# A change to a kernel

A Trainium2 kernel in Tile for eight cores. Each change is traced through the code before it is run; then its result is given, and at the end why.

## The inputs

From the reference program:

~~~python
D_MODEL = 2048
BATCH = 1
SEQ = 256
DEPTH = 2
RET_HEAD_DIM = 256
RET_HEADS = (D_MODEL // 2) // RET_HEAD_DIM
RET_WIDTH = RET_HEADS * RET_HEAD_DIM
RET_CHUNK = 128
POOL_WINDOWS = (2, 4, 8, 16)
POOL_WIDTH = D_MODEL - RET_WIDTH
POOL_GROUP = POOL_WIDTH // len(POOL_WINDOWS)
EVEN_IN = 4 * RET_WIDTH + POOL_WIDTH
ATTN_HEAD_DIM = 64
ATTN_Q_HEADS = D_MODEL // ATTN_HEAD_DIM
ATTN_KV_HEADS = ATTN_Q_HEADS // 8
ATTN_GROUP = ATTN_Q_HEADS // ATTN_KV_HEADS
ATTN_Q_WIDTH = ATTN_Q_HEADS * ATTN_HEAD_DIM
ATTN_KV_WIDTH = ATTN_KV_HEADS * ATTN_HEAD_DIM
ODD_IN = ATTN_Q_WIDTH + 2 * ATTN_KV_WIDTH
WINDOW = 128
ATTN_BLOCK = 128
D_FF = 5632
CONV_WIDTH = 3
N_EVEN = (DEPTH + 1) // 2
N_ODD = DEPTH // 2
DEEPNORM_ALPHA = (2 * DEPTH) ** 0.25
DEEPNORM_BETA = (8 * DEPTH) ** -0.25
LN_EPS = 1e-5
kernel_name = 'hybrid_retention_pool_swa_sink_convffn'
_drawn_inputs = setup_float32
def setup_float32(seed: int = 0) -> dict:
    key = jax.random.key(0)
    ks = jax.random.split(key, 16)
    def nrm(k, shape, scale):
        return jax.random.normal(k, shape, jnp.float32) * scale
    return {
        'x': nrm(ks[0], (BATCH, SEQ, D_MODEL), 1.0),
        'ln_gain': 1.0 + nrm(ks[1], (DEPTH, 2, D_MODEL), 0.02),
        'ln_bias': nrm(ks[2], (DEPTH, 2, D_MODEL), 0.02),
        'even_w_in': nrm(ks[3], (N_EVEN, D_MODEL, EVEN_IN), D_MODEL ** -0.5),
        'pool_w': nrm(ks[4], (N_EVEN, len(POOL_WINDOWS), POOL_GROUP, POOL_GROUP), POOL_GROUP ** -0.5),
        'pool_scale': 1.0 + nrm(ks[5], (N_EVEN, POOL_WIDTH), 0.1),
        'even_w_out': nrm(ks[6], (N_EVEN, D_MODEL, D_MODEL), DEEPNORM_BETA * D_MODEL ** -0.5),
        'attn_w_qkv': nrm(ks[7], (N_ODD, D_MODEL, ODD_IN), D_MODEL ** -0.5),
        'attn_b_qkv': nrm(ks[8], (N_ODD, ODD_IN), 0.02),
        'attn_sinks': nrm(ks[9], (N_ODD, ATTN_Q_HEADS), 0.5),
        'attn_w_out': nrm(ks[10], (N_ODD, ATTN_Q_WIDTH, D_MODEL), DEEPNORM_BETA * ATTN_Q_WIDTH ** -0.5),
        'ffn_w_in': nrm(ks[11], (DEPTH, D_MODEL, 2 * D_FF), D_MODEL ** -0.5),
        'ffn_conv_w': nrm(ks[12], (DEPTH, CONV_WIDTH, 2 * D_FF), CONV_WIDTH ** -0.5),
        'ffn_conv_b': nrm(ks[13], (DEPTH, 2 * D_FF), 0.02),
        'ffn_w_out': nrm(ks[14], (DEPTH, D_FF, D_MODEL), DEEPNORM_BETA * D_FF ** -0.5),
    }
def setup_float32(seed=0):
    import zlib
    import numpy as np
    out = dict(_drawn_inputs(seed))
    spreads = {}
    factors = {'attn_b_qkv': 8.0, 'attn_sinks': 5.103, 'ffn_conv_b': 6.075}
    for name, (base, spread) in spreads.items():
        noise = np.random.default_rng([zlib.crc32(name.encode()), seed]).standard_normal(out[name].shape)
        drawn = base * np.exp(spread * noise) if base else spread * noise
        out[name] = jnp.asarray(drawn.astype(out[name].dtype))
    for name, factor in factors.items():
        out[name] = (out[name] * factor).astype(out[name].dtype)
    return out
def setup_inputs():
    return {k: jnp.asarray(v).astype(jnp.bfloat16) for k, v in setup_float32(0).items()}
~~~

## The kernel

This version passes the check below.

~~~python
import math
import numpy as np
import ml_dtypes
import concourse.bass as bass
from concourse import mybir
from concourse.libnrt import (
    TRN2_NUM_CORES_PER_NODE,
    PhysicalAddress,
    get_dma_mask_from_physical,
    logical_to_physical_core_id,
)
from concourse.kernels.custom_comms.operand import DstId, remote_transfer
BF = mybir.dt.bfloat16
F32 = mybir.dt.float32
ALU = mybir.AluOpType
AF = mybir.ActivationFunctionType
AX = mybir.AxisListType
D = 2048
S = 256
KB = D // 128
ALPHA = float((2 * 2) ** 0.25)
EPS = 1e-5
FF = 5632
FC = FF // 8
NCH = 2
N = S // NCH
NG = N + 2
IN_FLIGHT = 1100 * 1024
ALLC = ("core_a", "core_b", "hbm")
PAIR = ("core_a", "core_b")
def input_shard_spec():
    return {
        "ln_gain": (None, None, ALLC),
        "ln_bias": (None, None, ALLC),
        "even_w_in": (None, "hbm", None),
        "pool_w": (None, PAIR, None, "hbm"),
        "pool_scale": (None, ALLC),
        "attn_sinks": (None, ALLC),
        "attn_w_out": (None, ALLC, None),
        "ffn_w_out": (None, ALLC, None),
    }
def _tables():
    j = np.arange(128)[:, None].astype(np.float64)
    i = np.arange(128)[None, :].astype(np.float64)
    dec = np.zeros((4, 128, 256))
    pool = np.zeros((4, 128, 384))
    for h in range(4):
        lg = math.log1p(-(2.0 ** (-5.0 - h)))
        sc = 256.0 ** -0.5
        dec[h, :, :128] = np.where(i >= j, np.exp(lg * np.maximum(i - j, 0)), 0.0) * sc
        dec[h, :, 128:] = np.exp(lg * (128 + i - j)) * sc
        w = (2, 4, 8, 16)[h]
        t = np.arange(256)[None, :]
        s = np.arange(256)[:, None]
        p = ((s <= t) & (s > t - w)) / np.minimum(t + 1, w) - (s == t)
        pool[h, :, :256] = p[:128]
        pool[h, :, 256:] = p[128:, 128:]
    slopes = (2.0 ** (-8.0 / 32)) ** np.arange(1, 33)
    slo = np.broadcast_to(slopes.reshape(8, 1, 4), (8, 128, 4)).astype(np.float32)
    hi = slo.astype(ml_dtypes.bfloat16).astype(np.float32)
    slo = np.concatenate([hi, slo - hi], axis=2)
    qi = np.arange(128)[:, None]
    kj = np.arange(256)[None, :]
    delta = 128 + qi - kj
    nd = np.where((delta >= 0) & (delta < 128), -delta, -1e30)
    return (
        dec.astype(np.float32),
        pool.astype(ml_dtypes.bfloat16),
        np.ascontiguousarray(slo).astype(np.float32),
        nd.astype(ml_dtypes.bfloat16),
        np.eye(128).astype(ml_dtypes.bfloat16),
    )
def _pair_plan():
    plans = []
    for slot in (0, 1):
        phys = [logical_to_physical_core_id(lg, slot, trn_type="TRN2") for lg in range(TRN2_NUM_CORES_PER_NODE)]
        to = {}
        for lg, ps in enumerate(phys):
            pd = phys[lg ^ 1]
            to[ps] = (pd, get_dma_mask_from_physical(ps, pd))
        plans.append(to)
    return plans
def kernel(tc, ins, outs):
    nc = tc.nc
    out = outs[0]
    G = [list(range(8))]
    dec_np, pool_np, slo_np, nd_np, id_np = _tables()
    dec_d = nc.inline_tensor(dec_np, name="dec_t")
    pool_d = nc.inline_tensor(pool_np, name="pool_t")
    slo_d = nc.inline_tensor(slo_np, name="slo_t")
    nd_d = nc.inline_tensor(nd_np, name="nd_t")
    id_d = nc.inline_tensor(id_np, name="id_t")
    ET = mybir.EngineType
    with (
        tc.sbuf_pool(name="const", bufs=1) as cp,
        tc.sbuf_pool(name="win", bufs=4) as wip,
        tc.sbuf_pool(name="win1", bufs=2) as wip1,
        tc.sbuf_pool(name="win2", bufs=2) as wip2,
        tc.sbuf_pool(name="wout", bufs=8) as wop,
        tc.sbuf_pool(name="act", bufs=1) as ap_,
        tc.sbuf_pool(name="tmp", bufs=2) as tp,
        tc.sbuf_pool(name="tmp1", bufs=1) as tp1,
        tc.sbuf_pool(name="tmp3", bufs=3) as tp3,
        tc.psum_pool(name="ps", bufs=5) as pp,
        tc.psum_pool(name="ps2", bufs=2) as pp2,
        tc.psum_pool(name="ps3", bufs=1) as pp3,
    ):
        flight = []
        def wait_for(d, name, reason):
            tc.add_manual_dep(d.ins, name,
                              mybir.DependencyInfo(mybir.DependencyClass.Sync, mybir.DependencyReason.DATA), reason=reason)
        def ld(out, in_, limit=IN_FLIGHT):
            d = nc.sync.dma_start(out=out, in_=in_)
            size = 2 * math.prod(out.shape)
            left = limit - size
            for prev, n in reversed(flight):
                if left < n:
                    wait_for(d, prev, "few loads in flight")
                    break
                left -= n
            flight.append((d.ins.name, size))
            return d
        queue = []
        def later(out, in_):
            queue.append((out, in_))
        def pump(size=None, after=None, limit=IN_FLIGHT):
            while queue and (size is None or size > 0):
                o, i = queue.pop(0)
                d = ld(o, i, limit)
                if after is not None:
                    wait_for(d, after.ins.name, "behind an exchange")
                    after = None
                if size is not None:
                    size -= 2 * math.prod(o.shape)
        ident = cp.tile([128, 128], BF, name="ident")
        ld(out=ident[:], in_=id_d[:, :])
        pid = nc.sync.partition_id()
        pair = pid // 2
        half = pid % 2
        krows = lambda a: a.rearrange("(k p) c -> p k c", p=128)
        xin_t = wop.tile([128, D], BF, name="wout")
        xin = [xin_t[:, c * 1024:(c + 1) * 1024] for c in range(NCH)]
        for c in range(NCH):
            ld(out=xin[c], in_=ins["x"][0, c * N:(c + 1) * N, bass.ds(half * 1024, 1024)])
        ewin = ins["even_w_in"]
        win0 = []
        for g, ks in enumerate(((0, 2, 4), (4, 8))):
            t = wip1.tile([128, 8192], BF, name="win1") if g == 0 else wip2.tile([128, 7168], BF, name="win2")
            tv = t[:, 0:5120].rearrange("p (k c) -> p k c", k=4)
            for k, e in zip(ks, ks[1:]):
                rows = slice(k * 128, e * 128)
                for b in range(5):
                    ld(out=tv[:, k - 4 * g:e - 4 * g, b * 256:(b + 1) * 256],
                       in_=krows(ewin[0, rows, bass.ds(b * 1024 + pair * 256, 256)]))
            win0 += [tv[:, k, :] for k in range(4)]
        dec = cp.tile([128, 256], F32, name="dec")
        ld(out=dec[:], in_=dec_d[bass.ds(pair, 1), :, :].rearrange("o p f -> (o p) f"))
        pmat = cp.tile([128, 384], BF, name="pmat")
        ld(out=pmat[:], in_=pool_d[bass.ds(pair, 1), :, :].rearrange("o p f -> (o p) f"))
        pw = cp.tile([128, 2, 128], BF, name="pw")
        ld(out=pw[:], in_=krows(ins["pool_w"][0, 0, :, :]))
        psc_b = cp.tile([128, 1], BF, name="psc_b")
        ld(out=psc_b[:], in_=ins["pool_scale"][0, :].rearrange("(p b) -> p b", b=1))
        ewo = ins["even_w_out"]
        wout0 = []
        for k in range(2):
            t = wop.tile([128, D], BF, name="wout")
            later(out=t[:], in_=ewo[0, bass.ds(k * 1024 + pid * 128, 128), :])
            wout0.append(t[:])
        snd_t = ap_.tile([128, NCH, 8, 2 * N], BF, name="snd")
        snd = [snd_t[:, c] for c in range(NCH)]
        PW = 1280
        snd_f = snd_t[:].rearrange("p c r f -> p (c r f)")
        psnd = snd_f[:, 0:2 * PW].rearrange("p (c f) -> p c f", c=2)
        xo_in = snd_f[:, 2 * PW:2 * PW + NCH * 256].rearrange("p (c f) -> p c f", c=NCH)
        later(out=xo_in, in_=ins["x"][0, :, bass.ds(pid * 256, 256)].rearrange("(c p) f -> p c f", p=N))
        slo = cp.tile([128, 8], F32, name="slo")
        later(out=slo[:], in_=slo_d[bass.ds(pid, 1), :, :].rearrange("o p f -> (o p) f"))
        nd = cp.tile([128, 256], BF, name="nd")
        later(out=nd[:], in_=nd_d[:, :])
        lng_b = cp.tile([128, 2, 4, 2], BF, name="lng_b")
        for gi, nm in enumerate(("ln_gain", "ln_bias")):
            later(out=lng_b[:, gi, :, :], in_=ins[nm][:, :, :].rearrange("l s (b p) -> p (l s) b", p=128))
        def load_conv(l):
            t = cp.tile([8, FC], BF, name=f"cwr{l}")
            for b in range(2):
                later(out=t[b * 4:b * 4 + 3, :], in_=ins["ffn_conv_w"][l, :, bass.ds(b * FF + pid * FC, FC)])
                later(out=t[b * 4 + 3:b * 4 + 4, :], in_=ins["ffn_conv_b"][l:l + 1, bass.ds(b * FF + pid * FC, FC)])
            return t
        def load_ffn_in(l):
            fw = ins["ffn_w_in"]
            cwr = load_conv(l)
            win = []
            for g, (c0, n, kk) in enumerate(((0, 256, 4), (256, 448, 2))):
                if g == 0:
                    ts = [wip.tile([128, 4096], BF, name="win") for b in range(2)]
                else:
                    ts = [wip1.tile([128, 8192], BF, name="win1"), wip2.tile([128, 7168], BF, name="win2")]
                tv = [t[:].rearrange("p (k c) -> p k c", k=KB) for t in ts]
                for b in range(2):
                    for k in range(0, KB, kk):
                        later(out=tv[b][:, k:k + kk, 0:n],
                              in_=krows(fw[l, k * 128:(k + kk) * 128, bass.ds(b * FF + pid * FC + c0, n)]))
                win.append(tv)
            return win, cwr
        def load_ffn_out(l):
            wo = []
            for k in range(6):
                n = 128 if k < 5 else 64
                t = wop.tile([128, D], BF, name="wout")
                for h in range(2):
                    later(out=t[0:n, h * 1024:(h + 1) * 1024],
                       in_=ins["ffn_w_out"][l, k * 128:k * 128 + n, h * 1024:(h + 1) * 1024])
                wo.append(t[:])
            return wo
        ffn0 = load_ffn_in(0)
        wo0 = load_ffn_out(0)
        n_ffn0 = len(queue)
        wq = cp.tile([128, KB, 384], BF, name="wq")
        qw = ins["attn_w_qkv"]
        for k in range(0, KB, 4):
            later(out=wq[:, k:k + 4, 0:256], in_=krows(qw[0, k * 128:(k + 4) * 128, bass.ds(pid * 256, 256)]))
            later(out=wq[:, k:k + 4, 256:320], in_=krows(qw[0, k * 128:(k + 4) * 128, bass.ds(2048 + pair * 64, 64)]))
            later(out=wq[:, k:k + 4, 320:384], in_=krows(qw[0, k * 128:(k + 4) * 128, bass.ds(2304 + pair * 64, 64)]))
        bq = cp.tile([128, 3], BF, name="bq")
        bqi = ins["attn_b_qkv"]
        later(out=bq[:, 0:2], in_=bqi[0, bass.ds(pid * 256, 256)].rearrange("(b p) -> p b", p=128))
        for hh in range(2):
            later(out=bq[hh * 64:hh * 64 + 64, 2:3],
               in_=bqi[0, bass.ds(2048 + hh * 256 + pair * 64, 64)].rearrange("(p i) -> p i", i=1))
        snk_b = cp.tile([128, 4], BF, name="snk_b")
        later(out=snk_b[:], in_=ins["attn_sinks"][0:1, :].broadcast_to((128, 4)))
        wao = []
        for k in range(2):
            t = wop.tile([128, D], BF, name="wout")
            later(out=t[:], in_=ins["attn_w_out"][0, k * 128:(k + 1) * 128, :])
            wao.append(t[:])
        ones = cp.tile([128, 128], BF, name="ones")
        identf = cp.tile([128, 128], F32, name="identf")
        nhalf = cp.tile([128, 1], F32, name="nhalf")
        lng = cp.tile([128, 2, 4, 2], F32, name="lng")
        psc = cp.tile([128, 1], F32, name="psc")
        nsnk = cp.tile([128, 4], F32, name="nsnk")
        diag = cp.tile([128, 8, 128], BF, name="diag")
        bqf = cp.tile([128, 3], F32, name="bqf")
        snk = cp.tile([128, 4], F32, name="snk")
        cwf = cp.tile([128, 4, 11], F32, name="cwf")
        dummy = cp.tile([128, 1], F32, name="dummy")
        rs = [ap_.tile([128, 8, 2 * N], BF, name=f"rs{c}") for c in range(NCH)]
        ag = [ap_.tile([128, 8, 2, NG], BF, name=f"ag{c}") for c in range(NCH)]
        zs = [ap_.tile([128, 2, NG], BF, name=f"zs{c}") for c in range(NCH)]
        RM = [ap_.tile([128, 2, N], F32, name=f"RM{c}") for c in range(NCH)]
        base = [ap_.tile([128, N], BF, name=f"base{c}") for c in range(NCH)]
        corr = ap_.tile([128, 12, N], BF, name="corr")
        halo = ap_.tile([128, 6, 2, 2], BF, name="halo")
        sr = [ap_.tile([128, 8, 2], F32, name=f"sr{c}") for c in range(NCH)]
        prcv = [ap_.tile([128, PW], BF, name=f"prcv{c}") for c in range(NCH)]
        xo = [ap_.tile([128, 2, N], BF, name=f"xo{c}") for c in range(NCH)]
        mm = nc.tensor.matmul
        pst = pp3.tile([128, 512], F32, name="pst")
        def warm(n):
            for _ in range(2 * n):
                mm(pst[:, 384:512], ones[:], ones[:], start=True, stop=True)
        def acc():
            return pp.tile([128, 512], F32, name="acc")
        def table(func):
            nc.scalar.activation(dummy[:], nhalf[:], func)
        with (
            tc.collective(
                replica_groups=G,
                shared_outs=[t[:] for t in rs] + [t[:] for t in ag] + [t[:] for t in sr] + [t[:] for t in prcv],
                sems=4 * NCH * 3 + NCH,
            ) as cc,
            tc.manual_schedule(engines={ET.PE, ET.DVE, ET.Activation, ET.Pool}),
        ):
            sems = list(cc.sems)
            nc.vector.memset(ones[:], 1.0)
            warm(18)
            nc.vector.memset(nhalf[:], -0.5)
            for c in range(NCH):
                nc.gpsimd.memset(base[c][:], 0.0)
            nc.gpsimd.memset(corr[:], 0.0)
            table(AF.Silu)
            nc.gpsimd.tensor_copy(identf[:], ident[:])
            def xk(c, kb):
                return ag[c][:, kb // 2, kb % 2, :]
            xT = [ag[c][:].rearrange("p r b n -> p (r b) n")[:, :, 0:N] for c in range(NCH)]
            for c in range(NCH):
                for g4 in range(2):
                    pt = pp2.tile([128, 4, N], BF, name="tr")
                    for q in range(4):
                        kb = g4 * 4 + q
                        nc.tensor.transpose(pt[:, q, :], xin[c][:, kb * 128:(kb + 1) * 128], ident[:])
                    eng = nc.vector.tensor_copy if g4 % 2 == 0 else nc.scalar.copy
                    eng(xT[c][:, g4 * 4:g4 * 4 + 4, :], pt[:])
                    warm(4)
            pqk = [acc() for _ in range(NCH)]
            pvg = [acc() for _ in range(NCH)]
            pu = acc()
            for k in range(KB // 2):
                for c in range(NCH):
                    for m in range(4):
                        mm(pqk[c][:, m * N:(m + 1) * N], win0[k][:, m * 128:(m + 1) * 128], xT[c][:, k, :],
                           start=(k == 0 and m == 0), stop=(k == KB // 2 - 1), skip_group_check=True)
                    mm(pvg[c][:], xT[c][:, k, :], win0[k][:, 512:1024], start=(k == 0), stop=(k == KB // 2 - 1))
                    mm(pu[:, c * 256:(c + 1) * 256], xT[c][:, k, :], win0[k][:, 1024:1280],
                       start=(k == 0 and c == 0), stop=(k == KB // 2 - 1), skip_group_check=True)
            ffn1 = load_ffn_in(1)
            warm(24)
            pump(800 * 1024)
            hs, last = [], {}
            for c in range(NCH):
                nc.scalar.copy(psnd[:, c, 0:512], pqk[c][:])
                nc.vector.tensor_copy(psnd[:, c, 512:1024], pvg[c][:])
                last["p2p"] = nc.scalar.copy(psnd[:, c, 1024:1280], pu[:, c * 256:(c + 1) * 256])
            pump(2200 * 1024, after=last["p2p"])
            plans = _pair_plan()
            for c in range(NCH):
                psem = sems[4 * NCH * 3 + c]
                for arm in tc.SwitchCoreId(
                    [ET.Pool], n=TRN2_NUM_CORES_PER_NODE if plans[0] == plans[1] else 4 * TRN2_NUM_CORES_PER_NODE
                ):
                    pd, mask = plans[arm.node_id_4 & 1][arm.pa.phys]
                    pa_ = PhysicalAddress.from_phys(pd)
                    cc.remote_dma_fused([remote_transfer(
                        dst_ids=[DstId(rid=pa_.rid, pnc=pa_.pnc)], dma_engine_mask=mask,
                        remote_sem=psem.sem, src=psnd[:, c, :], dst=prcv[c][:])])
                cc.wait_inc(psem, 16, acquire=[prcv[c][:]])
            for c in range(NCH):
                h = prcv[c]
                nc.vector.tensor_add(h[:], psnd[:, c, :], h[:])
                hs.append(h)
            sg = []
            for c in range(NCH):
                t = ap_.tile([128, 256], BF, name=f"sg{c}")
                nc.scalar.activation(t[:], hs[c][:, 768:1024], AF.Silu)
                sg.append(t)
            table(AF.Gelu)
            nc.gpsimd.tensor_copy(psc[:], psc_b[:])
            own = nc.tensor.partition_id()
            own = (own % 2) * 128
            def residual_in(c):
                pt = pp2.tile([128, 4, N], BF, name="tr")
                for b in range(2):
                    nc.tensor.transpose(pt[:, b, :], xo_in[:, c, b * 128:(b + 1) * 128], ident[:])
                nc.vector.tensor_copy(xo[c][:], pt[:, 0:2, :])
            def out_proj(c, ys, ws):
                for g4 in range(4):
                    po = acc()
                    for q in range(4):
                        m = g4 * 4 + q
                        for i, (y, w) in enumerate(zip(ys, ws)):
                            kk = y.shape[0]
                            mm(po[:, q * N:(q + 1) * N], w[0:kk, m * 128:(m + 1) * 128], y,
                               start=(i == 0), stop=(i == len(ys) - 1))
                    eng = nc.vector.tensor_copy if g4 % 2 == 0 else nc.scalar.copy
                    last["out"] = eng(snd[c][:, 2 * g4:2 * g4 + 2, :].rearrange("p a b -> p (a b)"), po[:])
                    yield
            def exchange_ln(si, c, pe_sum):
                s0, s1, s2 = sems[(si * NCH + c) * 3:(si * NCH + c) * 3 + 3]
                inc = cc.remote_dma_broadcast_einops(rs[c][:], snd[c][:], remote_sem=s0,
                                                     rearrange="R p S f -> S p R f")
                cc.wait_inc(s0, inc, acquire=[rs[c][:]])
                if si < 3:
                    nc.gpsimd.tensor_copy(zs[c][:, :, N:NG].rearrange("p b g -> p g b"), lng_b[:, :, si, :])
                yield
                if pe_sum:
                    pz = acc()
                    for r in range(8):
                        mm(pz[:, 0:2 * N], ident[:], rs[c][:, r, :], start=(r == 0), stop=(r == 7))
                    total = pz[:, 0:2 * N]
                else:
                    a1 = tp1.tile([128, 4, 2 * N], BF, name="a1")
                    nc.vector.tensor_add(a1[:], rs[c][:, 0:4, :], rs[c][:, 4:8, :])
                    a2 = tp1.tile([128, 2, 2 * N], BF, name="a2")
                    nc.vector.tensor_add(a2[:], a1[:, 0:2, :], a1[:, 2:4, :])
                    a3 = tp.tile([128, 2 * N], BF, name="a3")
                    nc.vector.tensor_add(a3[:], a2[:, 0, :], a2[:, 1, :])
                    total = a3[:]
                z = tp.tile([128, 2, N], BF, name="z")
                nc.vector.scalar_tensor_tensor(z[:].rearrange("p a b -> p (a b)"),
                                               xo[c][:].rearrange("p a b -> p (a b)"), ALPHA, total,
                                               ALU.mult, ALU.add)
                if si < 3:
                    nc.scalar.mul(zs[c][:, 0, 0:N], z[:, 0, :], lng[:, 0, si, 0:1])
                    last["z"] = nc.vector.tensor_scalar(zs[c][:, 1, 0:N], z[:, 1, :], lng[:, 0, si, 1:2], None, ALU.mult)
                    inc = cc.remote_dma_broadcast_einops(
                        ag[c][:].rearrange("p r b n -> p r (b n)"), zs[c][:].rearrange("p b n -> p (b n)"),
                        remote_sem=s2, repeat="R p f -> S p R f")
                    cc.wait_inc(s2, inc, acquire=[ag[c][:]])
                zq = tp.tile([128, 2, N], BF, name="zq")
                nc.scalar.activation(zq[:], z[:], AF.Square)
                yield
                for j, src in enumerate((z, zq)):
                    for b in range(2):
                        mm(pst[:, j:j + 1], src[:, b, :], ones[:, 0:1], start=(b == 0), stop=(b == 1))
                row = tp.tile([128, 2], F32, name="row")
                nc.scalar.mul(row[:], pst[:, 0:2], 1.0 / D)
                inc = cc.remote_dma_broadcast_einops(sr[c][:], row[:], remote_sem=s1, repeat="R p f -> S p R f")
                cc.wait_inc(s1, inc, acquire=[sr[c][:]])
                yield
                sm = tp.tile([128, 2], F32, name="sm")
                nc.vector.tensor_reduce(sm[:], sr[c][:].rearrange("p r f -> p f r"), AX.X, ALU.add)
                nv = tp.tile([128, 1], F32, name="nv")
                nc.vector.scalar_tensor_tensor(nv[:], sm[:, 0:1], sm[:, 0:1], sm[:, 1:2], ALU.mult, ALU.subtract)
                ve = tp.tile([128, 1], F32, name="ve")
                nc.vector.tensor_scalar(ve[:], nv[:], -1.0, EPS, ALU.mult, ALU.add)
                rm = tp.tile([128, 4], F32, name="rm")
                nc.gpsimd.tensor_tensor(rm[:, 0:1], ve[:], nhalf[:], ALU.pow)
                nc.vector.tensor_scalar(rm[:, 2:3], sm[:, 0:1], -1.0, None, ALU.mult)
                nc.vector.tensor_mul(rm[:, 3:4], ve[:], rm[:, 0:1])
                nc.vector.tensor_mul(rm[:, 1:2], rm[:, 2:3], rm[:, 0:1])
                yield
                if si < 3:
                    mm(pst[0:2, 256:384], rm[:, 2:4], identf[:], start=True, stop=True)
                for j in range(2):
                    mm(pst[:, j * N:(j + 1) * N], rm[:, j:j + 1].broadcast_to((128, 128)), identf[:], start=True, stop=True)
                bc = lambda t, j: t[:, j * N:(j + 1) * N].rearrange("p (o n) -> p o n", o=1).broadcast_to((128, 2, N))
                if si < 3:
                    nc.vector.tensor_copy(base[c][0:2, :], pst[0:2, 256:384])
                    rmf = RM[c][:].rearrange("p a n -> p (a n)")
                    nc.scalar.copy(rmf, pst[:, 0:2 * N])
                    yield
                    t1 = tp1.tile([128, 2, N], F32, name="t1")
                    nc.gpsimd.tensor_mul(t1[:], z[:], bc(rmf, 0))
                    nc.gpsimd.tensor_add(t1[:], t1[:], bc(rmf, 1))
                    for b in range(2):
                        nc.gpsimd.tensor_scalar(xo[c][:, b, :], t1[:, b, :], lng[:, 0, si, b:b + 1],
                                                lng[:, 1, si, b:b + 1], ALU.mult, ALU.add)
                    yield
                    return
                yield
                t1 = tp1.tile([128, 2, N], F32, name="t1")
                nc.vector.tensor_mul(t1[:], z[:], bc(pst, 0))
                nc.vector.tensor_add(t1[:], t1[:], bc(pst, 1))
                nc.scalar.activation(xo[c][:, 0, :], t1[:, 0, :], AF.Identity,
                                     scale=lng[:, 0, si, 0:1], bias=lng[:, 1, si, 0:1])
                nc.vector.tensor_scalar(xo[c][:, 1, :], t1[:, 1, :], lng[:, 0, si, 1:2],
                                        lng[:, 1, si, 1:2], ALU.mult, ALU.add)
                pt = pp2.tile([128, 4, N], BF, name="tr")
                for b in range(2):
                    nc.tensor.transpose(pt[:, b, :], xo[c][:, b, :], ident[:])
                ft = tp.tile([128, 256], BF, name="a3")
                nc.vector.tensor_copy(ft[:].rearrange("p (a b) -> p a b", a=2), pt[:, 0:2, :])
                inc = cc.remote_dma_broadcast_einops(rs[c][:], ft[:], remote_sem=s2, repeat="R p f -> S p R f")
                cc.wait_inc(s2, inc, acquire=[rs[c][:]])
                nc.sync.dma_start(out=out[0, c * N:(c + 1) * N, :].rearrange("p (r f) -> p r f", r=8), in_=rs[c][:])
                yield
            def run(gen):
                for _ in gen:
                    pass
            ys = [[ap_.tile([128, N], BF, name=f"y{c}_{i}") for i in range(6)] for c in range(NCH)]
            def norm_rows(ph, slots, nb, bias=None):
                wc = tp.tile([128, 3, 2], BF, name="wc")
                cols = ph.rearrange("p (b n) -> p b n", n=NG)[:, :, N:NG]
                if bias is None:
                    nc.vector.tensor_copy(wc[:, 0:nb, :], cols)
                else:
                    nc.vector.tensor_copy(wc[:, 0:nb, 0:1], cols[:, :, 0:1])
                    nc.vector.tensor_add(wc[:, 0:nb, 1], cols[:, :, 1], bias)
                yield
                pt = pp2.tile([128, 4, N], BF, name="tr")
                for b in range(nb):
                    nc.tensor.transpose(pt[0:2, b, :], wc[:, b, :], ident[:])
                nc.scalar.copy(corr[0:2, slots:slots + nb, :], pt[0:2, 0:nb, :])
                yield
            def ffn_in(win, seq):
                def main(c, i, b, ph):
                    nn = NG if c == 0 else N
                    for k in range(KB):
                        if i < 2:
                            w = win[0][b][:, k, i * 128:(i + 1) * 128]
                        elif i < 5:
                            w = win[1][b][:, k, (i - 2) * 128:(i - 1) * 128]
                        else:
                            w = win[1][0][:, k, 384:512]
                        mm(ph[:, b * NG:b * NG + nn], w, xk(c, k)[:, 0:nn], start=(k == 0 and b == 0),
                           stop=(k == KB - 1), skip_group_check=True)
                def corrected(c, i, ph):
                    for b in range(2 if i < 5 else 1):
                        mm(ph[:, b * NG:b * NG + N], corr[:, 2 * i + b, :], base[c][:], start=False, stop=True,
                           skip_group_check=True)
                def conv(c, i, ph):
                    nb = 2 if i < 5 else 1
                    hb = tp3.tile([128, 2, 2 + N], BF, name="hb")
                    nc.scalar.copy(hb[:, 0:nb, 0:2], halo[:, i, 0:nb, :])
                    nc.vector.tensor_mul(hb[:, 0:nb, 2:2 + N],
                                         ph[:, 0:nb * NG].rearrange("p (b n) -> p b n", n=NG)[:, :, 0:N],
                                         RM[c][:, 0:1, :].broadcast_to((128, nb, N)))
                    cis = [b * 5 + i if i < 5 else 10 for b in range(nb)]
                    t0 = tp.tile([128, 2, N], BF, name="cv")
                    t2 = tp.tile([128, 2, N], BF, name="cx")
                    for b, ci in enumerate(cis):
                        nc.scalar.activation(t0[:, b, :], hb[:, b, 2:2 + N], AF.Identity, scale=cwf[:, 2, ci:ci + 1],
                                             bias=cwf[:, 3, ci:ci + 1])
                        nc.gpsimd.tensor_scalar(t2[:, b, :], hb[:, b, 0:N], cwf[:, 0, ci:ci + 1], None, ALU.mult)
                    if c == 0:
                        nc.scalar.copy(halo[:, i, 0:nb, :], hb[:, 0:nb, N:N + 2])
                    yield
                    t1 = tp.tile([128, 2, N], BF, name="cw")
                    for b, ci in enumerate(cis):
                        nc.vector.tensor_scalar(t1[:, b, :], hb[:, b, 1:1 + N], cwf[:, 1, ci:ci + 1], None, ALU.mult)
                    nc.vector.tensor_add(t0[:, 0:nb, :], t0[:, 0:nb, :], t1[:, 0:nb, :])
                    nc.vector.tensor_add(t1[:, 0:nb, :], t0[:, 0:nb, :], t2[:, 0:nb, :])
                    hc = [t1[:, b, :] for b in range(2)]
                    m = 128 if i < 5 else 64
                    ge = tp.tile([128, N], BF, name="ge")
                    nc.scalar.activation(ge[0:m, :], hc[0][0:m, :], AF.Gelu)
                    if i < 5:
                        val = hc[1]
                    else:
                        nc.vector.tensor_copy(hc[1][0:64, :], hc[0][64:128, :])
                        val = hc[1][0:64, :]
                    yield
                    nc.vector.tensor_mul(ys[c][i][0:m, :], ge[0:m, :], val)
                    yield
                ahead, late = None, []
                def advance(new):
                    if new:
                        g = conv(*new)
                        next(g)
                        late.append(g)
                    for g in late[:-1] if new else late[:]:
                        next(g)
                        next(g)
                        late.remove(g)
                for c, i in seq:
                    ph = acc()
                    main(c, i, 0, ph)
                    yield
                    if ahead:
                        next(ahead[3])
                    if i < 5:
                        main(c, i, 1, ph)
                    ready, ahead_new = [], None
                    if ahead:
                        corrected(*ahead[:3])
                        ready.append(ahead[:3])
                    if c == 0:
                        nb = 2 if i < 5 else 1
                        rows = norm_rows(ph[:, 0:nb * NG], 2 * i, nb)
                        next(rows)
                        ahead_new = (c, i, ph, rows)
                    else:
                        corrected(c, i, ph)
                        ready.append((c, i, ph))
                    ahead = ahead_new
                    for r in ready:
                        advance(r)
                    yield
                if ahead:
                    next(ahead[3])
                    corrected(*ahead[:3])
                    advance(ahead[:3])
                advance(None)
            def mixer(c, res):
                qT = lambda b, cc_: hs[cc_][:, b * N:(b + 1) * N]
                kT = lambda b, cc_: hs[cc_][:, 256 + b * N:256 + (b + 1) * N]
                ps = acc()
                for j in range(c + 1):
                    for b in range(2):
                        mm(ps[:, j * N:(j + 1) * N], kT(b, j), qT(b, c), start=(b == 0), stop=(b == 1))
                pq = acc()
                for b in range(2):
                    for j in range(c + 1):
                        off = 256 if j == 1 else c * 128
                        mm(pq[:, b * N:(b + 1) * N], hs[j][:, 1024 + b * 128:1152 + b * 128], pmat[:, off:off + 128],
                           start=(j == 0), stop=(j == c))
                sT = tp.tile([128, 2, N], BF, name="pT")
                for j in range(c + 1):
                    dd = dec[:, 0:128] if j == c else dec[:, 128:256]
                    nc.vector.tensor_mul(sT[:, j, :], ps[:, j * N:(j + 1) * N], dd)
                pl = tp.tile([128, 2, N], BF, name="yat")
                nc.scalar.copy(pl[:].rearrange("p a b -> p (a b)"), pq[:, 0:2 * N])
                yield
                py = acc()
                for j in range(c + 1):
                    mm(py[:, 0:256], sT[:, j, :], hs[j][:, 512:768], start=(j == 0), stop=(j == c))
                pz = acc()
                for b in range(2):
                    mm(pz[:, 0:N], pw[:, b, :], pl[:, b, :], start=(b == 0), stop=(b == 1))
                yp = tp.tile([128, N], BF, name="yp")
                nc.scalar.mul(yp[:], pz[:, 0:N], psc[:, 0:1])
                bst = tp.tile([128, 6], F32, name="bst")
                nc.vector.bn_stats(bst[:], py[:, 0:256])
                mv = tp.tile([128, 2], F32, name="mv")
                nc.vector.bn_aggr(mv[:], bst[:])
                ve = tp.tile([128, 1], F32, name="ve")
                nc.vector.tensor_scalar(ve[:], mv[:, 1:2], EPS, None, ALU.add)
                rr = tp.tile([128, 1], F32, name="rr")
                nc.gpsimd.tensor_tensor(rr[:], ve[:], nhalf[:, 0:1], ALU.pow)
                yc = tp1.tile([128, 256], F32, name="yc")
                nc.vector.scalar_tensor_tensor(yc[:], py[:, 0:256], mv[:, 0:1], sg[c][:], ALU.subtract, ALU.mult)
                yg = tp.tile([128, 256], BF, name="yg")
                nc.vector.tensor_scalar(yg[:], yc[:], rr[:, 0:1], None, ALU.mult)
                yield
                pt = pp2.tile([128, 4, N], BF, name="tr")
                nc.tensor.transpose(pt[:, 0, :], yg[:, bass.ds(own, 128)], ident[:])
                yr = tp.tile([128, N], BF, name="yr")
                nc.vector.tensor_copy(yr[:], pt[:, 0, :])
                res += [yr[:], yp[:]]
                yield
            exs = {}
            def start(si, c, pe_sum=True):
                exs[si, c] = exchange_ln(si, c, pe_sum)
                next(exs[si, c])
            def step(si, c):
                next(exs[si, c])
            nc.gpsimd.tensor_copy(lng[:], lng_b[:])
            y0, y1 = [], []
            m0, m1 = mixer(0, y0), mixer(1, y1)
            next(m0)
            next(m0)
            warm(4)
            next(m1)
            next(m0)
            run(out_proj(0, y0, wout0))
            start(0, 0)
            pump(1024 * 1024, after=last["out"])
            residual_in(0)
            next(m1)
            step(0, 0)
            pump(256 * 1024, after=last["z"])
            next(m1)
            residual_in(1)
            for n, _ in enumerate(out_proj(1, y1, wout0)):
                if n == 1:
                    step(0, 0)
            start(0, 1)
            pump(after=last["out"])
            qa = ap_.tile([128, 4, N], BF, name="qa")
            kv = ap_.tile([128, S], BF, name="kv")
            va_ = ap_.tile([128, NCH, 64], BF, name="va_")
            def attn_prep():
                nc.gpsimd.memset(qa[64:128, :, :], 0.0)
                nc.gpsimd.tensor_copy(snk[:], snk_b[:])
                nc.gpsimd.tensor_scalar(nsnk[:], snk[:], -1.0, None, ALU.mult)
                for j in range(8):
                    nc.gpsimd.tensor_scalar(diag[:, j, :], ident[:], slo[:, j:j + 1], None, ALU.mult)
            def ffn_prep(win, wo):
                nc.gpsimd.memset(halo[:], 0.0)
                nc.gpsimd.memset(wo[5][64:128, :], 0.0)
                for c in range(NCH):
                    nc.gpsimd.memset(ys[c][5][64:128, :], 0.0)
                pt = pp2.tile([128, 4, N], BF, name="tr")
                ptf = pt[:].rearrange("p a b -> p (a b)")
                for i in range(6):
                    w = 128 if i < 5 else 64
                    nc.tensor.transpose(ptf[0:w, i * 8:i * 8 + 8], win[1][:, i * 128:i * 128 + w], ident[0:8, 0:8])
                nc.vector.tensor_copy(cwf[:, :, 0:10].rearrange("p q (b i) -> p i b q", b=2),
                                      ptf[:, 0:40].rearrange("p (i b q) -> p i b q", i=5, b=2))
                for b in range(2):
                    nc.vector.tensor_copy(cwf[b * 64:b * 64 + 64, :, 10], ptf[0:64, 40 + b * 4:44 + b * 4])
            def pack_tail(win):
                nc.vector.tensor_copy(win[0][1][0][:, :, 448:512], win[0][1][1][:, :, 384:448])
            ya = [[y[:] for y in ys[c]] for c in range(NCH)]
            ffn_prep(ffn0, wo0)
            warm(4)
            seq = [(0, 0), (0, 1), (1, 0), (1, 1)] + [(c, i) for c in range(2) for i in range(2, 6)]
            for n, _ in enumerate(ffn_in(ffn0[0], seq)):
                if n == 0:
                    step(0, 0)
                if n == 1:
                    step(0, 0)
                    step(0, 1)
                if n in (2, 3, 4):
                    step(0, 1)
                if n == 13:
                    pack_tail(ffn0)
                if n == 16:
                    attn_prep()
            table(AF.Exp)
            step(0, 0)
            run(out_proj(0, ya[0], wo0))
            start(1, 0, pe_sum=False)
            step(0, 1)
            for n, _ in enumerate(out_proj(1, ya[1], wo0)):
                if n == 0:
                    step(1, 0)
                if n in (2, 3):
                    step(1, 0)
            start(1, 1, pe_sum=False)
            wo1 = load_ffn_out(1)
            pump()
            def attn_chunk(c):
                nk = (c + 1) * N
                k0 = 128 if c == 0 else 0
                hg = 4 if c == 0 else 2
                sc = [acc() for _ in range(4 // hg)]
                pss = [sc[h // hg][:, (h % hg) * nk:(h % hg + 1) * nk] for h in range(4)]
                for h in range(4):
                    first = (h == 0) if c == 0 else (h % 2 == 0)
                    for j in range(2):
                        mm(pss[h], diag[:, j * 4 + h, :], nd[:, k0:256], start=(first and j == 0), stop=False,
                           skip_group_check=True)
                pa = acc()
                nn = NG if c == 0 else N
                yield
                for m in range(3):
                    for k in range(KB):
                        mm(pa[:, m * NG:m * NG + nn], wq[:, k, m * 128:(m + 1) * 128], xk(c, k)[:, 0:nn],
                           start=(k == 0 and m == 0), stop=(k == KB - 1), skip_group_check=True)
                    if c == 0 and m == 1:
                        g = norm_rows(pa[:, 0:2 * NG], 0, 2, bq[:, 0:2])
                        next(g)
                if c == 0:
                    next(g)
                    g = norm_rows(pa[:, 2 * NG:3 * NG], 2, 1, bq[:, 2:3])
                    next(g)
                    next(g)
                yield
                for m in range(3):
                    mm(pa[:, m * NG:m * NG + N], corr[:, m, :], base[c][:], start=False, stop=True, skip_group_check=True)
                nc.vector.tensor_mul(kv[:, c * N:(c + 1) * N], pa[:, 2 * NG:2 * NG + N], RM[c][:, 0, :])
                for h in range(4):
                    pb, m = (h % 2) * 64, h // 2
                    nc.vector.scalar_tensor_tensor(qa[0:64, h, :], pa[pb:pb + 64, m * NG:m * NG + N], 0.125,
                                                   RM[c][pb:pb + 64, 0, :], ALU.mult, ALU.mult)
                warm(5)
                ptt = pp2.tile([128, 4, N], BF, name="tr")
                nc.tensor.transpose(ptt[:, 0, :], kv[:, c * N:(c + 1) * N], ident[:])
                nc.scalar.copy(va_[:, c, :], ptt[:, 0, 64:128])
                mx = tp.tile([128, 4], F32, name="mx")
                nm = tp.tile([128, 4], F32, name="nm")
                ls = tp.tile([128, 4], F32, name="ls")
                es = tp.tile([128, 4], F32, name="es")
                rd = tp.tile([128, 4], F32, name="rd")
                for h in range(4):
                    mm(pss[h], qa[:, h, :], kv[:, 0:nk], start=False, stop=True,
                       skip_group_check=True)
                P = tp1.tile([128, 4, 256], BF, name="a1")
                for g in range(0, 4, hg):
                    nc.vector.tensor_reduce(mx[:, g:g + hg], sc[g // hg][:].rearrange("p (h k) -> p h k", h=hg), AX.X, ALU.max)
                    nc.vector.scalar_tensor_tensor(nm[:, g:g + hg], mx[:, g:g + hg], -1.0, nsnk[:, g:g + hg], ALU.mult, ALU.min)
                    for h in range(g, g + hg):
                        nc.scalar.activation(P[:, h, 0:nk], pss[h], AF.Exp, bias=nm[:, h:h + 1], accum_out=ls[:, h:h + 1])
                nc.vector.tensor_add(es[:], snk[:], nm[:])
                nc.scalar.activation(es[:], es[:], AF.Exp)
                yield
                if c == 1:
                    warm(8)
                po = acc()
                ptt = None
                hp = 4 // (c + 1)
                for g in range(0, 4, hp):
                    ptt = pp2.tile([128, 4, N], BF, name="tr")
                    for h in range(g, g + hp):
                        for j in range(c + 1):
                            nc.tensor.transpose(ptt[:, (h - g) * (c + 1) + j, :], P[:, h, j * N:(j + 1) * N], ident[:])
                    pT = tp.tile([128, 4, N], BF, name="pT4")
                    for e in range(2):
                        eng = nc.vector.tensor_copy if e == 0 else nc.scalar.copy
                        eng(pT[:, 2 * e:2 * e + 2, :], ptt[:, 2 * e:2 * e + 2, :])
                    for h in range(g, g + hp):
                        for j in range(c + 1):
                            mm(po[:, h * 64:(h + 1) * 64], pT[:, (h - g) * (c + 1) + j, :], va_[:, j, :],
                               start=(j == 0), stop=(j == c))
                nc.vector.tensor_add(rd[:], ls[:], es[:])
                nc.vector.reciprocal(rd[:], rd[:])
                yt = tp.tile([128, 4, 64], BF, name="yg")
                nc.vector.tensor_mul(yt[:], po[:, 0:256].rearrange("p (h d) -> p h d", h=4),
                                     rd[:].rearrange("p (h o) -> p h o", o=1).broadcast_to((128, 4, 64)))
                ptt = pp2.tile([128, 4, N], BF, name="tr")
                for m in range(2):
                    nc.tensor.transpose(ptt[:, m, :], yt[:].rearrange("p h d -> p (h d)")[:, m * 128:(m + 1) * 128], ident[:])
                yat = tp.tile([128, 2, N], BF, name="yat")
                nc.vector.tensor_copy(yat[:], ptt[:, 0:2, :])
                yield from out_proj(c, [yat[:, 0, :], yat[:, 1, :]], wao)
            a0, a1 = attn_chunk(0), attn_chunk(1)
            next(a0)
            step(1, 0)
            next(a0)
            step(1, 1)
            step(1, 0)
            next(a0)
            step(1, 1)
            next(a1)
            next(a1)
            step(1, 1)
            for n, _ in enumerate(a0):
                if n == 1:
                    step(1, 1)
                    step(1, 1)
                if n == 2:
                    next(a1)
            start(2, 0, pe_sum=False)
            table(AF.Gelu)
            ffn_prep(ffn1, wo1)
            for n, _ in enumerate(a1):
                if n == 0:
                    step(2, 0)
                if n in (1, 3):
                    step(2, 0)
            pack_tail(ffn1)
            start(2, 1, pe_sum=False)
            g = ffn_in(ffn1[0], [(0, i) for i in range(6)] + [(1, i) for i in range(6)])
            for n, _ in enumerate(g):
                if n == 0:
                    step(2, 0)
                if n in (1, 3, 6, 8):
                    step(2, 1)
                if n == 13:
                    step(2, 0)
                    run(out_proj(0, ya[0], wo1))
                    start(3, 0, pe_sum=False)
                if n in (15, 17, 19, 20, 22):
                    step(3, 0)
            step(2, 1)
            run(out_proj(1, ya[1], wo1))
            start(3, 1)
            for _ in range(5):
                step(3, 1)
~~~

## The check

Each version is built for the chip and then run in the instruction-level simulator with its race detector on. The run must end, and the outputs must be finite and agree with the reference within bounds. A version can fail by a data race, a semaphore race, a deadlock, NaN or inf, wrong values, a read of memory that it has not written, or a refusal by the build. The simulator fills memory that was never written with NaN and refuses most reads of bytes that still belong to an earlier tile. Tile gives a tile its slot at its first write; tiles of one tag take their slots in the order in which the code first writes them, while other ready work may be reordered; a deadlock over slots is found when the kernel is built. The race detector takes semaphore waits and drains, with what follows from them, as order. Queue order serves between TensorE's matmuls and transposes, except in the row-tile case below; on another engine it does not order a compute instruction's write after an earlier compute instruction's read, whatever the distance. It also counts as data races, when nothing orders them, two engines on one PSUM bank and 32-partition quadrant, reads included; two matmuls from different row tiles of one tiling mode into one bank and quadrant; and two Pool instructions in which different Q7 cores both read or both write the same 16 partitions, the cores being counted from each operand's start partition. A wait on an engine's compute instruction covers its earlier compute instructions. Most reads of SBUF or PSUM bytes last written under another tensor's name are refused, padding included.

## Change 1, to the kernel above

~~~diff
--- before.py
+++ after.py
@@ -345,16 +345,21 @@
                     nc.tensor.transpose(pt[:, b, :], xo_in[:, c, b * 128:(b + 1) * 128], ident[:])
                 nc.vector.tensor_copy(xo[c][:], pt[:, 0:2, :])
             def out_proj(c, ys, ws):
-                for g4 in range(4):
-                    po = acc()
+                po = [acc() for _ in range(4)]
+                first = len(ys) - 2
+                def part(g4, lo, hi):
                     for q in range(4):
                         m = g4 * 4 + q
-                        for i, (y, w) in enumerate(zip(ys, ws)):
-                            kk = y.shape[0]
-                            mm(po[:, q * N:(q + 1) * N], w[0:kk, m * 128:(m + 1) * 128], y,
-                               start=(i == 0), stop=(i == len(ys) - 1))
+                        for i in range(lo, hi):
+                            mm(po[g4][:, q * N:(q + 1) * N], ws[i][:, m * 128:(m + 1) * 128], ys[i],
+                               start=(i == 0 and q == 0), stop=(i == len(ys) - 1), skip_group_check=True)
+                if first:
+                    for g4 in range(4):
+                        part(g4, 0, first)
+                for g4 in range(4):
+                    part(g4, first, len(ys))
                     eng = nc.vector.tensor_copy if g4 % 2 == 0 else nc.scalar.copy
-                    last["out"] = eng(snd[c][:, 2 * g4:2 * g4 + 2, :].rearrange("p a b -> p (a b)"), po[:])
+                    last["out"] = eng(snd[c][:, 2 * g4:2 * g4 + 2, :].rearrange("p a b -> p (a b)"), po[g4][:])
                     yield
             def exchange_ln(si, c, pe_sum):
                 s0, s1, s2 = sems[(si * NCH + c) * 3:(si * NCH + c) * 3 + 3]
@@ -515,27 +520,26 @@
                     nc.vector.tensor_mul(ys[c][i][0:m, :], ge[0:m, :], val)
                     yield
                 ahead, late = None, []
-                def advance(new):
-                    if new:
-                        g = conv(*new)
-                        next(g)
-                        late.append(g)
-                    for g in late[:-1] if new else late[:]:
+                def convolve():
+                    for g in late:
                         next(g)
                         next(g)
-                        late.remove(g)
+                    late.clear()
+                def evacuate(r):
+                    late.append(conv(*r))
+                    next(late[-1])
                 for c, i in seq:
                     ph = acc()
                     main(c, i, 0, ph)
+                    convolve()
                     yield
                     if ahead:
                         next(ahead[3])
                     if i < 5:
                         main(c, i, 1, ph)
-                    ready, ahead_new = [], None
                     if ahead:
                         corrected(*ahead[:3])
-                        ready.append(ahead[:3])
+                    ahead_new = None
                     if c == 0:
                         nb = 2 if i < 5 else 1
                         rows = norm_rows(ph[:, 0:nb * NG], 2 * i, nb)
@@ -543,16 +547,17 @@
                         ahead_new = (c, i, ph, rows)
                     else:
                         corrected(c, i, ph)
-                        ready.append((c, i, ph))
+                    if ahead:
+                        evacuate(ahead[:3])
+                    if c == 1:
+                        evacuate((c, i, ph))
                     ahead = ahead_new
-                    for r in ready:
-                        advance(r)
                     yield
                 if ahead:
                     next(ahead[3])
                     corrected(*ahead[:3])
-                    advance(ahead[:3])
-                advance(None)
+                    evacuate(ahead[:3])
+                convolve()
             def mixer(c, res):
                 qT = lambda b, cc_: hs[cc_][:, b * N:(b + 1) * N]
                 kT = lambda b, cc_: hs[cc_][:, 256 + b * N:256 + (b + 1) * N]
@@ -768,6 +773,7 @@
                 yield from out_proj(c, [yat[:, 0, :], yat[:, 1, :]], wao)
             a0, a1 = attn_chunk(0), attn_chunk(1)
             next(a0)
+            warm(10)
             step(1, 0)
             next(a0)
             step(1, 1)
@@ -786,10 +792,9 @@
             start(2, 0, pe_sum=False)
             table(AF.Gelu)
             ffn_prep(ffn1, wo1)
+            step(2, 0)
             for n, _ in enumerate(a1):
-                if n == 0:
-                    step(2, 0)
-                if n in (1, 3):
+                if n in (0, 2):
                     step(2, 0)
             pack_tail(ffn1)
             start(2, 1, pe_sum=False)
@@ -803,10 +808,12 @@
                     step(2, 0)
                     run(out_proj(0, ya[0], wo1))
                     start(3, 0, pe_sum=False)
-                if n in (15, 17, 19, 20, 22):
+                if n in (16, 19, 21, 23):
                     step(3, 0)
             step(2, 1)
-            run(out_proj(1, ya[1], wo1))
+            for n, _ in enumerate(out_proj(1, ya[1], wo1)):
+                if n == 0:
+                    step(3, 0)
             start(3, 1)
             for _ in range(5):
                 step(3, 1)
~~~

### Trace

1. Hunks in diff order.
 - `out_proj`: four `acc` tiles (PSUM, tag `acc`, 5 slots) declared at once. For six operands, blocks 0..3 of all four groups come first, then 4..5 and the copies. The start flag is set only at `i == 0 and q == 0`.
 - `ffn_in`: `advance` becomes `convolve`, run after the next item's `main(c, i, 0, ph)`, and `evacuate`, run at the item's end. Tags `hb`, `cv`, `cx`, `cw`, `ge`; tiles `ys`.
 - `warm(10)` after the first `next(a0)`: bank of `pst`, columns 384..511.
 - `step(2, 0)` moved before the `a1` loop; later steps at n = 0, 2. Tags `a1`, `a2`, `a3`, `z`, `zq`.
 - Tail: `step(3, 0)` at n = 16, 19, 21, 23, and once inside the last `out_proj`.

2. `out_proj` flags. Does one start per bank spoil the columns of q = 1..3? With q = 0, i = 0 the start clears the written-bits of the 2 KiB bank on all four quadrants; the first matmul of q = 1 then finds clear bits in its own columns and overwrites. The Trainium skill's PSUM page names this idiom for groups in disjoint columns of one bank. With `first == 4`, `part(g4, 4, 6)` has i = 4, 5 and only accumulates. With two operands, `first == 0` and the order is the old one apart from the flags. It closes.

3. `out_proj` operands. `ws[i][:, ...]` now takes all 128 rows. `wo[5][64:128]` and `ys[c][5][64:128]` are zeroed by `ffn_prep`, and `y.shape[0]` was already 128. No unwritten row enters.

4. `out_proj` slots. Four tiles are live in the six-operand form, out of five. At `run(out_proj(0, ya[0], wo0))` every `ph` has been read by a `conv` already emitted, so the four fit. During `out_proj(1, ya[1], wo0)`, `step(1, 0)` has `pe_sum=False` and takes no `acc`. In the last `out_proj`, `step(3, 0)` is past its sum and uses `pst` and a `tr` tile. In the two-operand form each `po[g4]` gets its slot at its first write, after the previous one's copy was emitted. No cycle on `acc`.

5. `ffn_in` tiles. `late` holds at most two convs: the `ahead` one and, for c = 1, the current one. Each holds one `cv`, one `cx` (2 slots) and one `hb` (3 slots), and `convolve()` clears `late` before the next `evacuate`. First trips, layer 0: item 0 (0,0) evacuates nothing; item 1 evacuates (0,0); item 2 (1,0) convolves (0,0), then evacuates (0,1) and (1,0). The `halo` row for i = 0 was written at item 1 before item 2 reads it. Space closes.

6. `ffn_in` completion. Layer 0 runs `out_proj` after the generator ends, with the final `convolve()` done. Layer 1 runs it at n = 13. Two yields per item make n = 13 the second yield of item 6, (1,0). In that half, `evacuate(ahead[:3])` takes item 5, (0,5), through only its first stage. Its `nc.vector.tensor_mul(ys[c][i][0:m, :], ge[0:m, :], val)` is emitted by the `convolve()` after item 7's first `main`, just before n = 14. So is `ys[0][5]` current when `run(out_proj(0, ya[0], wo1))` reads it? No: it still holds layer 0's values in rows 0..63. The old `advance` finished item 5 before n = 13, because item 6 was appended behind it. This makes 64 of each core's 704 channels wrong for the first 128 positions of layer 1: finite, and a wrong-values fault if the run gets that far.

7. `warm(10)`. It writes `pst` from PE. The bank's last readers in earlier steps precede it in the code and Tile makes PE wait for them; `step(1, 0)` uses the bank afterwards. Columns 384..511 are never read. It closes.

8. Moved `step(2, 0)`. With `pe_sum=False` its first lines are `a1 = tp1.tile([128, 4, 2 * N], BF, name="a1")` and a DVE add into it. `tp1` has `bufs=1`. The same pool and name serve `P = tp1.tile([128, 4, 256], BF, name="a1")` in `attn_chunk`. Is a `P` still awaited at the new place? `attn_chunk` yields after `pa = acc()`, after the projections, after `es`, then in `out_proj`. The `a1` generator has had `next(a1)` twice and a third at n == 2 of the `a0` loop. The third trip writes `P` for c = 1 and stops at the yield after `es`. The transposes reading `P` come in the fourth trip, the first of `for n, _ in enumerate(a1)`. Formerly `step(2, 0)` at n == 0 followed that trip; now it precedes it.

9. Following the wait. DVE reaches `nc.vector.tensor_add(a1[:], ...)`, which needs the only `a1` slot, held by `P` until its last reader. Those readers are on PE: for c = 1, `hp = 2`, so g = 0 transposes heads 0 and 1, and g = 2 transposes heads 2 and 3. Between the groups PE has `mm(po[...], pT[...], va_[...])`, whose `pT[:, 0:2]` comes from `nc.vector.tensor_copy` for e = 0. That copy sits on DVE behind the blocked add.

10. Can anything reorder out of this? `tc.manual_schedule` names PE, DVE, Activation and Pool, so these engines keep code order. PE waits for the DVE copy, the DVE copy is behind the add, the add waits for release of `P`, and the release waits for PE's transposes of heads 2 and 3. Giving the slot to the new tile first is no escape, since `P` was written earlier in the code under the same tag. The cycle is closed on every schedule.

11. Other step counts. `step(2, 0)` still totals five: one before the loop, n = 0 and 2, then n = 0 and n = 13 in `g`, and `exchange_ln` with si = 2 needs five after `start`. `step(3, 0)`: n = 16, 19, 21, 23 plus one makes five; 12 items give n = 0..23. Semaphore indices are untouched. Counts agree.

12. Weighing. Two faults stand: the slot cycle on tag `a1`, and the stale `ys[0][5]`. The cycle needs no particular timing and lies earlier in the program; slots are settled when the kernel is built, so it is met before any value is compared. The forecast is a deadlock over the single slot shared by `P` and the exchange's `a1`.

Verdict before the run: it deadlocks (chance of passing: 2 in 100).

### Result

The version deadlocked.

~~~text
concourse.bass_interp.DeadlockException: Deadlock detected!
Tile a1_2413 (needed by I-2414, InstTensorTensor from kernel.py::379) is waiting for a slot of tag 'a1' (without tag= or offset=, a tile's tag is its name) of pool 'tmp1' (bufs=1); all of that tag's slots are held by a1_2375.
If the tiles on a line above must be live at the same time, raise bufs= for their tag or give some of them another tag.
Core 0, ins I-2416, InstTensorTensor from kernel.py::381 deadlocked waiting for instruction I-2414, InstTensorTensor from kernel.py::379 to complete in instruction I-2416
Core 0, ins I-2418, InstTensorTensor from kernel.py::383 deadlocked waiting for instruction I-2416, InstTensorTensor from kernel.py::381 to complete in instruction I-2418
Core 0, ins I-2420, InstTensorScalarPtr from kernel.py::386 deadlocked waiting for instruction I-2418, InstTensorTensor from kernel.py::383 to complete in instruction I-2420
Core 0, ins I-2421, InstActivation from kernel.py::390 deadlocked waiting for instruction I-2420, InstTensorScalarPtr from kernel.py::386 to complete in instruction I-2421
Core 0, ins I-2422, InstTensorScalarPtr from kernel.py::391 deadlocked waiting for instruction I-2420, InstTensorScalarPtr from kernel.py::386 to complete in instruction I-2422
Core 0, ins I-2423, InstRemoteDMABroadcastHostgenTriggerAnt from kernel.py::392 deadlocked waiting for instruction I-2421, InstActivation from kernel.py::390 to complete in instruction I-2423
Core 0, ins I-2423, InstRemoteDMABroadcastHostgenTriggerAnt from kernel.py::392 deadlocked waiting for instruction I-2422, InstTensorScalarPtr from kernel.py::391 to complete in instruction I-2423
Core 0, ins I-2424, InstRemoteWaitInc from kernel.py::395 deadlocked waiting for instruction I-2423, InstRemoteDMABroadcastHostgenTriggerAnt from kernel.py::392 to complete in instruction I-2424
[cut]
~~~

## Trying a fix

Steps 8 to 10 found it: `a1_2413`, written by I-2414, is the exchange's `a1`, and `a1_2375` is `P`. The message is cut. The repair sends that add behind `P`'s transposes, and takes `out_proj` past the convolution of step 6's stale `ys[0][5]`.

~~~diff
--- before.py
+++ after.py
@@ -793,7 +793,6 @@
             table(AF.Gelu)
             ffn_prep(ffn1, wo1)
-            step(2, 0)
             for n, _ in enumerate(a1):
-                if n in (0, 2):
+                if n in (0, 1, 2):
                     step(2, 0)
             pack_tail(ffn1)
@@ -805,5 +804,5 @@
                 if n in (1, 3, 6, 8):
                     step(2, 1)
-                if n == 13:
+                if n == 14:
                     step(2, 0)
                     run(out_proj(0, ya[0], wo1))
~~~

At n = 0 every transpose of `P` is already emitted, so the add waits only on earlier work; `step(2, 0)` still totals five. At n = 14 `convolve()` has written `ys[0][5]`. The new risk is `acc`: item 7's open `ph` and four `po` fill exactly five slots, while `ph` of items 5 and 6 have had their reads emitted. `start(3, 0)` still precedes n = 16. No further fault shows, though layer 1 under the change is unrun. Chance of passing: 88 in 100.

The patched version passed the check.

The run confirms that the build gets past the slot wait and that the outputs agree, in the check only, not on a chip. The patch cures the fault. It gives up the sum's start ahead of chunk 1's last transposes and moves layer 1's `out_proj` one yield later. The move to `n == 14` was not run alone, so the stale `ys[0][5]` rests on the code.

## Why change 1 failed

Two tiles of one tag in a `bufs=1` pool live one after the other: the slot passes on only after the first tile's last reader. `manual_schedule` keeps PE and DVE in code order, so that reader must not wait, even through other engines, on work that stands behind the second tile's first write on the engine of that write. Before the change, `step(2, 0)` at n == 0 stood behind the transposes.

For `ys`, a generator's output is current only once its last stage is emitted; the old `advance` emitted it before n == 13.

On a chip. The build stops while the instructions are being ordered, so no program exists and nothing reaches a chip.

The trace in hindsight. The forecast was right, by the cause the message reports. Steps 8, 9 and 10 decided it, and they hold. The message shows the slot wait; the rest of the cycle, through `pT`, rests on the code.

The second fault, in step 6, was not reached by the failing run. The patched version lacks it: it runs that line at n == 14, after item 7's `convolve()`. No run shows what n == 13 would have given once the build passed.

To carry over. When a step of one generator is moved ahead of a step of another, list the tags they share whose slots can all be held, as with `bufs=1`. On engines held to code order, check that the last reader of each tile that must give up its slot is emitted before the next tile's first write, or else waits on nothing behind that write. When a generator's stages are deferred, recount the yield at which its output is complete before each reader.
